# A change to a kernel

A Trainium2 kernel in Tile. Each change is traced through the code before it is run; then its result is given, and at the end why.

## The inputs

From the reference program:

~~~python
D_MODEL = 1024
BATCH = 1
SEQ = 256
DEPTH = 1
DEC_BATCH = 1
DEC_SEQ = 1024
PAST_LEN = 128
BRANCH_WIDTH = D_MODEL // 2
N_BRANCH = 4
SSD_HEAD_DIM = 64
SSD_HEADS = BRANCH_WIDTH // SSD_HEAD_DIM
SSD_GROUPS = 2
SSD_STATE = 64
SSD_CONV = 5
SSD_CHUNK = 128
SSD_CONV_CH = BRANCH_WIDTH + 2 * SSD_GROUPS * SSD_STATE
POOL_WINDOWS = (2, 4, 8, 16)
POOL_GROUPS = 4
POOL_GROUP_DIM = BRANCH_WIDTH // POOL_GROUPS
SGU_CHUNK = 128
SGU_GROUPS = 4
SGU_GROUP_DIM = BRANCH_WIDTH // SGU_GROUPS
GLA_HEADS = 4
GLA_KEY_DIM = 64
GLA_VAL_DIM = BRANCH_WIDTH // GLA_HEADS
GLA_GATE_RANK = 16
GLA_GATE_NORMALIZER = 16.0
GLA_CHUNK = 64
D_FF = 4 * D_MODEL
RMS_EPS = 1e-6
COL_SIZES = (BRANCH_WIDTH, SSD_CONV_CH, 2 * SSD_HEADS,
             BRANCH_WIDTH,
             BRANCH_WIDTH, BRANCH_WIDTH,
             GLA_HEADS * GLA_KEY_DIM, GLA_HEADS * GLA_KEY_DIM,
             BRANCH_WIDTH, BRANCH_WIDTH, 2 * GLA_GATE_RANK,
             N_BRANCH * D_MODEL)
~~~

The reference program's inputs, by name, type and shape:

~~~text
x_prompt: float32 [1, 256, 1024]
x_sample: float32 [1, 1024, 1024]
norm_mix_pre: float32 [1, 1024]
w_in: float32 [1, 1024, 8496]
ssd_conv_w: float32 [1, 5, 768]
ssd_conv_b: float32 [1, 768]
ssd_a_log: float32 [1, 2, 8]
ssd_dt_bias: float32 [1, 2, 8]
ssd_d: float32 [1, 8]
ssd_norm: float32 [1, 512]
pool_w: float32 [1, 4, 128, 128]
pool_scale: float32 [1, 512]
sgu_norm: float32 [1, 512]
sgu_w: float32 [1, 4, 128, 128]
sgu_b: float32 [1, 4, 128]
gla_gate_w2: float32 [1, 2, 16, 256]
gla_gate_b: float32 [1, 2, 256]
gla_norm: float32 [1, 512]
w_branch: float32 [1, 4, 512, 1024]
w_out: float32 [1, 1024, 1024]
norm_mix_post: float32 [1, 1024]
norm_ffn_pre: float32 [1, 1024]
w_ff1: float32 [1, 1024, 4096]
w_ff2: float32 [1, 4096, 1024]
norm_ffn_post: float32 [1, 1024]
~~~

## The kernel

This version passes the check below. Parts that the changes do not touch are left out, as marked.

~~~python
from contextlib import ExitStack
import numpy as np
import concourse.bass as bass
import concourse.tile as tile
from concourse import mybir
from concourse._compat import with_exitstack
F32 = mybir.dt.float32
F32R = mybir.dt.float32r
U32 = mybir.dt.uint32
AF = mybir.ActivationFunctionType
ALU = mybir.AluOpType
AX = mybir.AxisListType
D = 1024
NTOK = 1280
NT = 10
CH = ((0, 256), (256, 512), (768, 512))
CT = ((0, 2), (2, 4), (6, 4))
SEQS = ((0, 2), (2, 10))
EPS = 1e-6
# ... lines 20 to 25 stand in the diff
               ("pool_scale", 4), ("gla_b", 4), ("gla_norm", 4)):
    SMALL[_n] = (_off, _w)
    _off += _w
NSMALL = _off
ROWS = {}
_off = 0
for _n, _w in (("mix_pre", 1024), ("mix_post", 1024), ("ffn_pre", 1024), ("ffn_post", 1024),
               ("ssd_norm", 512), ("sgu_norm", 512), ("sgu_b", 512)):
    ROWS[_n] = (_off, _w)
    _off += _w
NROWS = _off
Z_U = 0
XBC_U = Z_U + 8
MISC_U = XBC_U + 12
Q_U = MISC_U + 2
K_U = Q_U + 4
V_U = K_U + 4
R_U = V_U + 8
SV_U = R_U + 8
SU_U = SV_U + 8
PL_U = SU_U + 8
GATE_U = PL_U + 8
BR_U = GATE_U + 64
# ... lines 49 to 53 left out
def encoder_kernel(ctx, tc, x, wu, small, rows, w2, sguw, poolw, consts, y):
    nc = tc.nc
    PS = bass.MemoryType.PSUM
    PE, ACT, DVE, POOL, SP = nc.tensor, nc.scalar, nc.vector, nc.gpsimd, nc.sync
    def pool(name, bufs=1, **kw):
        return tc.alloc_tile_pool(name=name, bufs=bufs, reuse_waits="tile", **kw)
    dram = ctx.enter_context(tc.tile_pool(name="dram", bufs=1, space=bass.MemoryType.DRAM))
# ... lines 61 to 65 left out
    def mm_ps():
        return pmm.tile([128, 512], F32, tag="mm", name="mm", bufs=4)
    def mx_ps():
        return pmx.tile([128, 512], F32, tag="mx", name="mx", bufs=4)
    cst = cp.tile([128, 4, 128], F32, name="cst")
    SP.dma_start(out=cst, in_=consts)
    ident, maskf, maskb, ones = (cst[:, i, :] for i in range(4))
    sm = cp.tile([128, NSMALL], F32, name="sm")
    SP.dma_start(out=sm, in_=small)
    mh = cp.tile([128, 16], F32, name="mh")
    POOL.memset(mh, -0.5)
    def smv(name):
        o, w = SMALL[name]
        return sm[:, o:o + w]
# ... lines 80 to 82 left out
    def rstd_of(p, ss, n, count, eps, name):
        ms = p.tile([128, n], F32, tag=name + "ms", name=name + "ms", bufs=2)
        DVE.tensor_scalar(out=ms, in0=ss, scalar1=1.0 / count, scalar2=eps, op0=ALU.mult, op1=ALU.add)
        rs = p.tile([128, n], F32, tag=name + "rs", name=name + "rs", bufs=2)
        POOL.tensor_tensor(out=rs, in0=ms, in1=mh[:, 0:n], op=ALU.pow)
        return rs
    def wload(u):
        raw = wp.tile([128, 512], F32, tag="raw", name="raw", bufs=3)
        SP.dma_start(out=raw, in_=wu[u])
        hi = wp.tile([128, 512], F32R, tag="w", name="whi", bufs=16)
        lo = wp.tile([128, 512], F32R, tag="w", name="wlo", bufs=16)
        ACT.copy(out=hi, in_=raw)
        DVE.tensor_tensor(out=lo, in0=raw, in1=hi.bitcast(F32), op=ALU.subtract)
        return hi, lo
    class WA:
        def __init__(self, u0, nk):
            self.nk = nk
            self.u = [wload(u0 + i) for i in range(nk // 4)]
        def get(self, p, k):
            return self.u[k // 4][p][:, (k % 4) * 128:(k % 4 + 1) * 128]
    class WB:
        def __init__(self, u0, nk):
            self.nk = nk
            self.u = [wload(u0 + i) for i in range(nk)]
        def get(self, p, k):
            return self.u[k][p]
    PASSES = ((0, 0), (0, 1), (1, 0))
    def gemm_a(ps, w, act, c, n):
        j, last = 0, 3 * w.nk - 1
        for k in range(w.nk):
            for a, b in PASSES:
                PE.matmul(ps[:, :n], w.get(a, k), act.rhs(b, k, c), start=j == 0, stop=j == last)
                j += 1
    def gemm_b(ps, w, act, t):
        j, last = 0, 3 * w.nk - 1
        for k in range(w.nk):
            for a, b in PASSES:
                PE.matmul(ps, act.lhs(b, k, t), w.get(a, k), start=j == 0, stop=j == last)
                j += 1
    class Acts:
        def __init__(self, name):
            self.t = []
            for p in "hl":
                self.t.append([hp.tile([128, 8, 256], F32R, tag="h8", name=name + p + "0", bufs=10)] +
                              [hp.tile([128, 4, 512], F32R, tag="h8", name=f"{name}{p}{c}{g}", bufs=10)
                               for c in (1, 2) for g in (0, 1)])
        def rhs(self, p, k, c):
            if c == 0:
                return self.t[p][0][:, k, :]
            return self.t[p][2 * c - 1 + k // 4][:, k % 4, :]
        def lhs(self, p, k, t):
            c = 0 if t < 2 else 1 if t < 6 else 2
            o = (t - CT[c][0]) * 128
            return self.rhs(p, k, c)[:, o:o + 128]
        def put(self, p, g, t):
            c = 0 if t < 2 else 1 if t < 6 else 2
            o = (t - CT[c][0]) * 128
# ... lines 140 to 142 left out
    def transpose_in(act, src, t):
        for g in range(2):
            tp = mx_ps()
            for i in range(4):
                k = 4 * g + i
                PE.transpose(tp[:, i * 128:(i + 1) * 128], src[:, k * 128:(k + 1) * 128], ident)
            tp3 = tp.rearrange("p (a b) -> p a b", a=4)
            ACT.copy(out=act.put(0, g, t), in_=tp3)
            DVE.tensor_tensor(out=act.put(1, g, t), in0=tp3, in1=act.put(0, g, t).bitcast(F32), op=ALU.subtract)
    brd = [[dram.tile([4, 128, NTOK], F32, name=f"br{n}{p}") for p in "hl"] for n in range(4)]
    ev = pool("ev")
    hT = Acts("hT")
    p0 = pool("p0")
    g0 = p0.tile([128, D], F32, name="g0")
    SP.dma_start(out=g0, in_=row("mix_pre"))
    for t in range(NT):
        xt = p0.tile([128, D], F32, name="xt", bufs=3)
        SP.dma_start(out=xt, in_=x[t * 128:(t + 1) * 128, :])
        xn = p0.tile([128, D], F32, name="xn", bufs=2)
        ss = p0.tile([128, 1], F32, name="ss", bufs=2)
        ACT.activation(out=xn, in_=xt, func=AF.Square, accum_out=ss)
        rs = rstd_of(p0, ss, 1, D, EPS, "n0")
# ... lines 165 to 181 stand in the diff
    stb = sk.tile([128, NT, 256], F32, name="stb")
    cwh = sk.tile([128, 36], F32, name="cwh")
    ACT.mul(out=cwh, in_=sm[:, 0:36], mul=0.5)
    sv = pool("sv")
    w = WA(MISC_U, 8)
    misc = sv.tile([64, NTOK], F32, name="misc")
    for c, (c0, n) in enumerate(CH):
        ps = mm_ps()
        gemm_a(ps, w, hT, c, n)
        ACT.copy(out=misc[:, c0:c0 + n], in_=ps[0:64, :n])
    def s4(name):
# ... lines 193 to 195 left out
    tp = mx_ps()
    for t in range(NT):
        PE.transpose(tp[:, t * 16:(t + 1) * 16], misc[32:48, t * 128:(t + 1) * 128], ident[32:48, 32:48])
    dtx, dt, dtt, dtu = s4("dtx"), s4("dt"), s4("dtt"), s4("dtu")
    for d in range(2):
        DVE.tensor_tensor(out=dtx[:, d], in0=tp[:, :160].rearrange("p (t e h) -> p e t h", t=NT, e=2)[:, d],
                          in1=smv("dt_bias")[:, 8 * d:8 * d + 8].unsqueeze(1).to_broadcast([128, NT, 8]), op=ALU.add)
    fx, fd, ft, fu = flat(dtx), flat(dt), flat(dtt), flat(dtu)
    ACT.activation(out=ft, in_=fx, func=AF.Abs)
    ACT.activation(out=ft, in_=ft, func=AF.Exp, scale=-1.0)
    DVE.tensor_scalar(out=fu, in0=ft, scalar1=1.0, scalar2=None, op0=ALU.add)
    ACT.activation(out=fd, in_=fu, func=AF.Ln)
    DVE.scalar_tensor_tensor(out=fd, in0=fx, scalar=0.0, in1=fd, op0=ALU.max, op1=ALU.add)
    DVE.scalar_tensor_tensor(out=ft, in0=fu, scalar=-1.0, in1=ft, op0=ALU.add, op1=ALU.subtract)
    DVE.reciprocal(out=fu, in_=fu)
    DVE.tensor_tensor(out=ft, in0=ft, in1=fu, op=ALU.mult)
    DVE.tensor_tensor(out=fd, in0=fd, in1=ft, op=ALU.subtract)
    ea = sk.tile([128, 16], F32, name="ea")
    ACT.activation(out=ea, in_=smv("a_log"), func=AF.Exp)
    for d in range(2):
        DVE.scalar_tensor_tensor(out=dtx[:, d], in0=dt[:, d], scalar=-1.0,
                                 in1=ea[:, 8 * d:8 * d + 8].unsqueeze(1).to_broadcast([128, NT, 8]),
                                 op0=ALU.mult, op1=ALU.mult)
    ps = mx_ps()
    PE.matmul(ps[:, 0:80], maskf, fx[:, 0:80], start=True, stop=True)
    PE.matmul(ps[:, 80:160], maskb, fx[:, 80:160], start=True, stop=True)
    PE.matmul(ps[:, 160:320], ones, fx, start=True, stop=True)
    acs, sdt, eacs = s4("acs"), dtt, dtu
    fa = flat(acs)
    ACT.copy(out=fa, in_=ps[:, 0:160])
    DVE.tensor_tensor(out=flat(sdt), in0=ps[:, 160:320], in1=fa, op=ALU.subtract)
    ACT.activation(out=flat(sdt), in_=flat(sdt), func=AF.Exp)
    DVE.tensor_tensor(out=flat(sdt), in0=flat(sdt), in1=fd, op=ALU.mult)
    ACT.activation(out=flat(eacs), in_=fa, func=AF.Exp)
    dec = sk.tile([128, 2, NT, 4], F32, name="dec")
# ... lines 231 to 235 left out
    for d in range(2):
        tp = mx_ps()
        PE.transpose(tp[0:80, 0:128], fa[:, 80 * d:80 * d + 80], ident)
        at = sk.tile([80, 128], F32, name="at", bufs=2)
        ACT.copy(out=at, in_=tp[0:80, 0:128])
        SP.dma_start(out=acsd[d].rearrange("t (h b) -> (t h) b", h=8), in_=at)
    def v8(a):
        return a.rearrange("p (h q) -> p h q", h=8)
    def bc8(a, n=64):
        return a.unsqueeze(2).to_broadcast([128, a.shape[1], n])
    def padt(t):
        return t * 128 if t < 2 else t * 128 + 4
    L = NTOK + 4
    xcm = [None] * 4
    for i in (4, 5, 0, 1, 2, 3):
        w = WA(XBC_U + 2 * i, 8)
        pad = sv.tile([128, NTOK + 8], F32, name="pad", bufs=2)
        for a, b in ((0, 2), (258, 262), (1286, 1288)):
            POOL.memset(pad[:, a:b], 0.0)
        for c, (c0, n) in enumerate(CH):
            ps = mm_ps()
            gemm_a(ps, w, hT, c, n)
            o = 2 + c0 if c == 0 else 6 + c0
            ACT.copy(out=pad[:, o:o + n], in_=ps[:, :n])
        acc = bc_cm[i - 4] if i >= 4 else sv.tile([128, L], F32, name="xcm", bufs=4)
        DVE.tensor_scalar(out=acc, in0=pad[:, 0:L], scalar1=cwh[:, 5 * i:5 * i + 1], scalar2=cwh[:, 30 + i:31 + i],
                          op0=ALU.mult, op1=ALU.add)
        for k in range(1, 5):
            DVE.scalar_tensor_tensor(out=acc, in0=pad[:, k:k + L], scalar=cwh[:, 5 * i + k:5 * i + k + 1], in1=acc,
                                     op0=ALU.mult, op1=ALU.add)
        ACT.activation(out=pad[:, 0:L], in_=acc, func=AF.Tanh)
        DVE.scalar_tensor_tensor(out=acc, in0=pad[:, 0:L], scalar=1.0, in1=acc, op0=ALU.add, op1=ALU.mult)
        if i < 4:
            xcm[i] = acc
        elif i == 4:
            for c, (t0, n) in enumerate(CT):
                tp = mx_ps()
                for q in range(n):
                    PE.transpose(tp[:, q * 128:(q + 1) * 128], acc[:, padt(t0 + q):padt(t0 + q) + 128], ident)
                ACT.copy(out=b_tm[:, t0:t0 + n, :].rearrange("p a b -> p (a b)"), in_=tp[:, :n * 128])
    def chunk_state(ps, xs, d, t, p):
        sx = p.tile([128, 512], F32, name="sx", bufs=1)
        DVE.tensor_tensor(out=v8(sx), in0=v8(xs), in1=bc8(sdt[:, d, t, :]), op=ALU.mult)
        for g in range(2):
            PE.matmul(ps[64 * g:64 * g + 64, 0:256], b_tm[:, t, 64 * g:64 * g + 64], sx[:, 256 * g:256 * g + 256],
# ... lines 281 to 301 stand in the diff
    SP.dma_start(out=w2t, in_=w2)
    gkd = [dram.tile([128, NTOK], F32, name=f"gkd{h}") for h in range(4)]
    for hh in range(4):
        g1 = sv.tile([128, NTOK], F32, tag="pad", name="g1", bufs=2)
        g2 = sv.tile([128, NTOK], F32, tag="pad", name="g2", bufs=2)
        gb = smv("gla_b")[:, hh:hh + 1]
        for c, (c0, n) in enumerate(CH):
            ps = mx_ps()
# ... lines 310 to 315 stand in the diff
        SP.dma_start(out=gkd[hh], in_=g1)
    sv.release()
# ... lines 318 to 326 stand in the diff
        E = []
        for d in range(2):
# ... lines 329 to 335 stand in the diff
            r = slice(64 * g, 64 * g + 64)
            ps = mx_ps()
            PE.matmul(ps[:, 0:128], bc_cm[0][r, p0t:p0t + 128], bc_cm[1][r, p0t:p0t + 128], start=True, stop=True)
            cb.append(ps)
        xd = []
        for d in range(2):
            cbm = sp.tile([128, 2, 128], F32, name="cbm", bufs=2)
            for g in range(2):
                DVE.tensor_tensor(out=cbm[:, g, :], in0=cb[g][:, 0:128], in1=(maskf, maskb)[d], op=ALU.mult)
            for h in range(8):
                eh = E[d][:, 128 * h:128 * h + 128]
                ACT.activation(out=eh, in_=eh, func=AF.Relu, scale=-1.0, bias=acs[:, d, t, h:h + 1])
            ACT.activation(out=E[d], in_=E[d], func=AF.Exp, scale=-1.0)
# ... lines 349 to 365 stand in the diff
        for g in range(2):
            r = slice(64 * g, 64 * g + 64)
# ... lines 368 to 374 stand in the diff
                              in1=eacs[:, d0:d0 + nd, t, 4 * g:4 * g + 4].unsqueeze(3).to_broadcast([128, nd, 4, 64]))
            for d in dirs:
                DVE.tensor_tensor(out=yt[:, cols], in0=yt[:, cols], in1=y2[:, 256 * d:256 * d + 256], op=ALU.add)
        if t < s1 - 1:
            ps = mx_ps()
            chunk_state(ps, xs, 0, t, sp)
            nf = sp.tile([128, 256], F32, name="rf", bufs=2)
# ... lines 382 to 390 stand in the diff
            ACT.activation(out=y2[:, 256 * g:256 * g + 256], in_=yt[:, 256 * g:256 * g + 256], func=AF.Square,
                           accum_out=ss[:, g:g + 1])
        rs = rstd_of(sp, ss, 2, 256, 4 * EPS, "ny")
# ... lines 394 to 399 stand in the diff
        bh = ev.tile([128, 512], F32R, tag="bo", name="bh", bufs=3)
        bl = ev.tile([128, 512], F32R, tag="bo", name="bl", bufs=3)
        ACT.copy(out=bh, in_=tp)
        DVE.tensor_tensor(out=bl, in0=tp, in1=bh.bitcast(F32), op=ALU.subtract)
# ... lines 404 to 436 stand in the diff
    reset = gp.tile([128, NT, 128], F32, name="reset")
    POOL.memset(reset, 1.0)
    POOL.memset(reset[0:64, :, 0:1], 0.0)
    POOL.memset(reset[64:128, :, 127:128], 0.0)
    rsf = reset.rearrange("p a b -> p (a b)")
    def bcl(a, n):
        return a.unsqueeze(2).to_broadcast([a.shape[0], a.shape[1], n])
    low = gp.tile([128, 128], F32, name="low")
# ... lines 445 to 451 stand in the diff
        g2 = gp.tile([128, NT, 128], F32, name="g2", bufs=1)
        f1, f2 = (a.rearrange("p a b -> p (a b)") for a in (g1, g2))
        SP.dma_start(out=f1, in_=gkd[hh])
        for dst, src in ((qt, qd), (kt, kd)):
            for b in range(2):
                SP.dma_start(out=dst[64 * b:64 * b + 64].rearrange("p a b -> p (a b)"),
                             in_=src[hh // 2][64 * (hh % 2):64 * (hh % 2) + 64, :])
        DVE.tensor_tensor_scan(out=f2[0:64], data0=rsf[0:64], data1=f1[0:64], initial=0.0, op0=ALU.mult, op1=ALU.add)
        DVE.tensor_tensor_scan(out=f2[64:128, ::-1], data0=rsf[64:128, ::-1], data1=f1[64:128, ::-1], initial=0.0,
                               op0=ALU.mult, op1=ALU.add)
        mid = gp.tile([128, NT], F32, name="mid", bufs=2)
        lst = gp.tile([128, NT], F32, name="lst", bufs=2)
        for b, (m, l) in enumerate(((63, 127), (64, 0))):
            r = slice(64 * b, 64 * b + 64)
            DVE.tensor_copy(out=mid[r], in_=g2[r, :, m])
            DVE.tensor_copy(out=lst[r], in_=g2[r, :, l])
        DVE.tensor_tensor(out=g2, in0=g2, in1=bcl(mid, 128), op=ALU.subtract)
        elm = gp.tile([128, NT], F32, name="elm", bufs=2)
        DVE.tensor_tensor(out=elm, in0=lst, in1=mid, op=ALU.subtract)
        for a in (mid, lst, elm):
            ACT.activation(out=a, in_=a, func=AF.Exp, scale=1.0 / 16)
        ACT.activation(out=f1, in_=f2, func=AF.Exp, scale=1.0 / 16)
# ... lines 474 to 494 stand in the diff
                order = list(range(s0, s1)) if d == 0 else list(range(s1 - 1, s0 - 1, -1))
                for a, b in zip(order[:-2], order[1:-1]):
                    DVE.scalar_tensor_tensor(out=sa[r, b, :], in0=sa[r, a, :], scalar=lst[r, b:b + 1], in1=sa[r, b, :],
                                             op0=ALU.mult, op1=ALU.add)
        ri = gp.tile([128, NT, 128], F32, name="ri", bufs=1)
        for s0, s1 in SEQS:
            POOL.memset(ri[0:64, s0, :], 0.0)
            POOL.memset(ri[64:128, s1 - 1, :], 0.0)
# ... lines 503 to 577 stand in the diff
    snb = up.tile([128, 512], F32, name="snb")
    SP.dma_start(out=snb, in_=row("sgu_norm"))
    sbb = up.tile([128, 512], F32, name="sbb")
    SP.dma_start(out=sbb, in_=row("sgu_b"))
    mixd = [dram.tile([128, 4, 128], F32, name=f"mixd{t}") for t in range(NT)]
    for t in range(NT):
        a = up.tile([128, 512], F32, name="va", bufs=2)
        SP.dma_start(out=a, in_=svd[t])
        jk = up.tile([128, 512], F32, name="jk", bufs=2)
        ss = up.tile([128, 1], F32, name="ssv", bufs=2)
# ... lines 588 to 593 stand in the diff
        mt = up.tile([128, 512], F32, name="mt", bufs=2)
        DVE.tensor_tensor(out=mt, in0=ps, in1=sbb, op=ALU.add)
        SP.dma_start(out=mixd[t], in_=mt.rearrange("p (g b) -> p g b", g=4))
    def branch_out(n_b, k, c0, n, src, scale):
        bh = ev.tile([128, 512], F32R, tag="bo", name="bh", bufs=3)
        bl = ev.tile([128, 512], F32R, tag="bo", name="bl", bufs=3)
        ACT.activation(out=bh[:, :n], in_=src, func=AF.Copy, scale=scale)
        DVE.scalar_tensor_tensor(out=bl[:, :n], in0=src, scalar=scale, in1=bh[:, :n].bitcast(F32),
                                 op0=ALU.mult, op1=ALU.subtract)
        for p, b in enumerate((bh, bl)):
            SP.dma_start(out=brd[n_b][p][k, :, c0:c0 + n], in_=b[:, :n].bitcast(F32))
# ... lines 605 to 611 stand in the diff
            DVE.tensor_tensor(out=mt[:, :n], in0=mt[:, :n], in1=a[:, :n], op=ALU.mult)
            branch_out(2, g, c0, n, mt[:, :n], 0.5)
    pw = up.tile([128, 4, 128], F32, name="pw")
    SP.dma_start(out=pw, in_=poolw)
    PL = NTOK + 32
    for g in range(4):
        win = 2 << g
        half = win // 2
        pad = up.tile([128, PL], F32, name="ppad", bufs=2)
        for a, b in ((0, 8), (264, 280), (1304, 1312)):
# ... lines 622 to 628 stand in the diff
            ln -= step
            DVE.tensor_tensor(out=s[:, :ln], in0=src[:, :ln], in1=src[:, step:step + ln], op=ALU.add)
            src, step = s, 2 * step
        for a0, n in ((8, 256), (280, 1024)):
            for pos in list(range(half)) + list(range(n - half + 1, n)):
                cnt = min(pos + half - 1, n - 1) - max(pos - half, 0) + 1
                j = a0 + pos - half
# ... lines 636 to 658 stand in the diff
    merged = mp.tile([128, 8, NTOK], F32, name="merged")
    gt = pool("gt")
    for j, n_b in enumerate(ORDER):
        br = [[gt.tile([128, NTOK], F32R, name=f"bt{p}{k}") for k in range(4)] for p in range(2)]
        for k in range(4):
            for p in range(2):
                SP.dma_start(out=br[p][k].bitcast(F32), in_=brd[n_b][p][k])
        class BrAct:
            def rhs(self, p, k, c):
                return br[p][k][:, CH[c][0]:CH[c][0] + CH[c][1]]
        def gate(d):
            if n_b not in EARLY:
                w = WA(GATE_U + 16 * n_b + 2 * d, 8)
            ths = []
            for c, (c0, n) in enumerate(CH):
                if d % 2:
                    th = wp.tile([128, 512], F32, tag="w", name="gth", bufs=16)
# ... lines 676 to 682 stand in the diff
                    ACT.activation(out=th[:, :n], in_=ps[:, :n], func=AF.Tanh, scale=0.5)
                ths.append(th)
            return ths
        nxt = gate(0)
        for d in range(8):
            ths = nxt
            wb = WA(BR_U + 8 * n_b + d, 4)
            if d < 7:
                nxt = gate(d + 1)
            for c, (c0, n) in enumerate(CH):
                ps = mm_ps()
                gemm_a(ps, wb, BrAct(), c, n)
                dst = merged[:, d, c0:c0 + n]
                th = ths[c][:, :n]
                if j == 0:
                    DVE.scalar_tensor_tensor(out=dst, in0=th, scalar=1.0, in1=ps[:, :n], op0=ALU.add, op1=ALU.mult)
                else:
                    DVE.scalar_tensor_tensor(out=th, in0=th, scalar=1.0, in1=ps[:, :n], op0=ALU.add, op1=ALU.mult)
                    DVE.tensor_tensor(out=dst, in0=dst, in1=th, op=ALU.add)
    gt.release()
    op = pool("op")
    h2T = Acts("h2T")
    mod = [dram.tile([128, 512], F32, name=f"mod{t}") for t in range(NT)]
    x2d = [dram.tile([128, D], F32, name=f"x2d{t}") for t in range(NT)]
    gpost = op.tile([128, D], F32, name="gpost")
    SP.dma_start(out=gpost, in_=row("mix_post"))
    sq0 = op.tile([128, NT], F32, name="sq0")
    gpre = op.tile([128, D], F32, name="gpre")
    SP.dma_start(out=gpre, in_=row("ffn_pre"))
    for half in range(2):
        w = WB(OUT_U + 8 * half, 8)
        for t in range(NT):
# ... lines 715 to 717 left out
            ACT.mul(out=sh, in_=m, mul=0.5)
            DVE.scalar_tensor_tensor(out=sl, in0=m, scalar=0.5, in1=sh.bitcast(F32), op0=ALU.mult, op1=ALU.subtract)
            class SpAct:
                def lhs(self, p, k, t):
                    return (sh, sl)[p][:, k, :]
            ps = mm_ps()
            gemm_b(ps, w, SpAct(), t)
# ... lines 725 to 733 left out
            xt = op.tile([128, D], F32, name="oxt", bufs=2)
            SP.dma_start(out=xt, in_=x[t * 128:(t + 1) * 128, :])
            ht = op.tile([128, D], F32, name="oht", bufs=2)
            ss = op.tile([128, 1], F32, name="oss", bufs=2)
            ACT.activation(out=ht[:, 0:512], in_=ps, func=AF.Square, accum_out=ss)
            DVE.tensor_tensor(out=ht[:, 512:1024], in0=ps, in1=gh, op=ALU.mult)
            s1 = op.tile([128, 1], F32, name="os1", bufs=2)
            DVE.tensor_tensor(out=s1, in0=ss, in1=sq0[:, t:t + 1], op=ALU.add)
            rs = rstd_of(op, s1, 1, D, EPS, "op")
# ... lines 743 to 748 left out
            rs = rstd_of(op, s2, 1, D, EPS, "oq")
# ... lines 750 to 756 left out
    SP.dma_start(out=gfin, in_=row("ffn_post"))
    hid, fin = {}, {}
    def ffn1(f):
        w = WA(FF1_U + 2 * f, 8)
        hh = fp.tile([128, NTOK], F32R, name="hidh", bufs=3)
        hl = fp.tile([128, NTOK], F32R, name="hidl", bufs=3)
        for c, (c0, n) in enumerate(CH):
# ... lines 764 to 771 left out
    def ffn2(fs, first, last):
        ws = [[wload(FF2_U + 2 * f + e) for e in range(2)] for f in fs]
        for t in range(NT):
            for e in range(2):
# ... lines 776 to 781 left out
                dst = acc[t][:, 512 * e:512 * e + 512]
# ... lines 783 to 786 left out
                if last:
                    if e == 0:
                        xt = fp.tile([128, D], F32, name="fx", bufs=2)
# ... lines 790 to 795 left out
    def finish(t):
        xt = fin[t][0]
        ss = fin[t][1]
        s1 = fp.tile([128, 1], F32, name="fs1", bufs=2)
        DVE.tensor_tensor(out=s1, in0=ss[:, 0:1], in1=ss[:, 1:2], op=ALU.add)
        rs = rstd_of(fp, s1, 1, D, EPS, "fn")
# ... lines 802 to 808 left out
    nxt = 0
# ... lines 810 to 879 left out
def kernel(**inputs):
# ... lines 881 to 884 left out
    for name, a in _layout({k: np.asarray(v) for k, v in inputs.items()}).items():
        a = np.ascontiguousarray(a)
        arrays[f"in_{name}_dram"] = a
        args.append(nc.dram_tensor(f"in_{name}_dram", a.shape, mybir.dt.from_np(a.dtype), kind="ExternalInput").ap())
    args.append(nc.dram_tensor("out_0_dram", (NTOK, D), F32, kind="ExternalOutput").ap())
# ... lines 890 to 894 left out
~~~

## The check

Each version is built for the chip and then run in the instruction-level simulator with its race detector on. The run must end, and the outputs must be finite and agree with the reference within bounds. A version can fail by a data race, a semaphore race, a deadlock, NaN or inf, wrong values, a read of memory that it has not written, or a refusal by the build. The simulator fills memory that was never written with NaN and refuses most reads of bytes that still belong to an earlier tile. Tile gives a tile its slot at its first write; tiles of one tag take their slots in the order in which the code first writes them, while other ready work may be reordered; a deadlock over slots is found when the kernel is built. The race detector takes semaphore waits and drains, with what follows from them, as order. Queue order serves between TensorE's matmuls and transposes, except in the row-tile case below; on another engine it does not order a compute instruction's write after an earlier compute instruction's read, whatever the distance. It also counts as data races, when nothing orders them, two engines on one PSUM bank and 32-partition quadrant, reads included; two matmuls from different row tiles of one tiling mode into one bank and quadrant; and two Pool instructions in which different Q7 cores both read or both write the same 16 partitions, the cores being counted from each operand's start partition. A wait on an engine's compute instruction covers its earlier compute instructions. Most reads of SBUF or PSUM bytes last written under another tensor's name are refused, padding included.

## Change 1, to the kernel above

~~~diff
--- before.py
+++ after.py
@@ -20,6 +20,11 @@
 DFF = 4096
 TCKW = dict(schedule_with_timeline_sim=True)
 EARLY = (0,)
+ORDER = (0, 2, 1, 3)
+GK_FILL = 2
+SSD_FILL = (4, 5)
+GLA_FILL = (1.5, 5, 2, 4, 2)
+SGU_FILL = (2, 4)
 SMALL = {}
 _off = 0
 for _n, _w in (("conv_w", 30), ("conv_b", 6), ("dt_bias", 16), ("a_log", 16), ("ssd_d", 8),
@@ -165,17 +170,93 @@
         DVE.scalar_tensor_tensor(out=xn, in0=xt, scalar=rs, in1=g0, op0=ALU.mult, op1=ALU.mult)
         transpose_in(hT, xn, t)
     p0.release()
-    zd = [dram.tile([128, 512], F32, name=f"zd{t}") for t in range(NT)]
+    def halves(ps, w, n, mm):
+        j, last = 0, 3 * w.nk - 1
+        for k in range(w.nk):
+            for a, b in PASSES:
+                mm(ps, w, a, b, k, j == 0, j == last)
+                j += 1
+            if k % 2:
+                yield 6 * n / 2400.0
+    def stream_a(w, evac):
+        for c, (c0, n) in enumerate(CH):
+            ps = mm_ps()
+            yield from halves(ps, w, n, lambda ps, w, a, b, k, st, sp: PE.matmul(
+                ps[:, :n], w.get(a, k), hT.rhs(b, k, c), start=st, stop=sp))
+            evac(ps, c, c0, n)
+    def stream_b(w, evac):
+        for t in range(NT):
+            ps = mm_ps()
+            yield from halves(ps, w, 512, lambda ps, w, a, b, k, st, sp: PE.matmul(
+                ps, hT.lhs(b, k, t), w.get(a, k), start=st, stop=sp))
+            evac(ps, t)
+    def scratch(name, n):
+        return [dram.tile([128, 512], F32, name=f"{name}{i}") for i in range(n)]
+    zd, vd, rd, svd = (scratch(nm, NT) for nm in ("zd", "vd", "rd", "svd"))
+    qd, kd = ([dram.tile([128, NTOK], F32, name=f"{nm}{i}") for i in range(2)] for nm in "qk")
+    sud, pld = ([scratch(f"{nm}{g}", 3) for g in range(4)] for nm in ("sud", "pld"))
+    gtd = [[scratch(f"gtd{n}{d}", 3) for d in range(8)] for n in EARLY]
+    def ev1(name):
+        return ev.tile([128, 512], F32, tag="e1", name=name, bufs=3)
+    def scaled(ps, n, mul):
+        e = ev1("se")
+        ACT.mul(out=e[:, :n], in_=ps[:, :n], mul=mul)
+        return e
     def silu2(ps, n):
-        th = ev.tile([128, 512], F32, tag="e1", name="th", bufs=3)
+        th = ev1("th")
         ACT.activation(out=th[:, :n], in_=ps[:, :n], func=AF.Tanh, scale=0.5)
         DVE.scalar_tensor_tensor(out=th[:, :n], in0=th[:, :n], scalar=1.0, in1=ps[:, :n], op0=ALU.add, op1=ALU.mult)
         return th
+    def gelu2(ps, n):
+        a = ev1("ga")
+        ACT.activation(out=a[:, :n], in_=ps[:, :n], func=AF.Square, scale=float(np.sqrt(0.044715)))
+        DVE.scalar_tensor_tensor(out=a[:, :n], in0=a[:, :n], scalar=1.0, in1=ps[:, :n], op0=ALU.add, op1=ALU.mult)
+        ACT.activation(out=a[:, :n], in_=a[:, :n], func=AF.Tanh, scale=float(np.sqrt(2.0 / np.pi)))
+        DVE.scalar_tensor_tensor(out=a[:, :n], in0=a[:, :n], scalar=1.0, in1=ps[:, :n], op0=ALU.add, op1=ALU.mult)
+        return a
+    def tanh_half(ps, n):
+        th = ev1("gt")
+        ACT.activation(out=th[:, :n], in_=ps[:, :n], func=AF.Tanh, scale=0.5)
+        return th
+    tasks = []
+    for dst, u0, mul in ((qd, Q_U, 0.125), (kd, K_U, 1.0)):
+        for i in range(2):
+            tasks.append((stream_a, WA, u0 + 2 * i, lambda ps, c, c0, n, d=dst[i], mul=mul: SP.dma_start(
+                out=d[:, c0:c0 + n], in_=scaled(ps, n, mul)[:, :n])))
+    tasks.append((stream_b, WB, V_U, lambda ps, t: SP.dma_start(out=vd[t], in_=scaled(ps, 512, 1.0))))
+    tasks.append((stream_b, WB, R_U, lambda ps, t: SP.dma_start(out=rd[t], in_=silu2(ps, 512))))
+    tasks.append((stream_b, WB, SV_U, lambda ps, t: SP.dma_start(out=svd[t], in_=gelu2(ps, 512))))
+    for dsts, u0, f in ((sud, SU_U, gelu2), (pld, PL_U, lambda ps, n: scaled(ps, n, 1.0))):
+        for g in range(4):
+            tasks.append((stream_a, WA, u0 + 2 * g, lambda ps, c, c0, n, d=dsts[g], f=f: SP.dma_start(
+                out=d[c][:, :n], in_=f(ps, n)[:, :n])))
+    for i, n_b in enumerate(EARLY):
+        for q in range(8):
+            tasks.append((stream_a, WA, GATE_U + 16 * n_b + 2 * q, lambda ps, c, c0, n, d=gtd[i][q]: SP.dma_start(
+                out=d[c][:, :n], in_=tanh_half(ps, n)[:, :n])))
+    def stream():
+        w = tasks[0][1](tasks[0][2], 8)
+        for i, (kind, load, u0, evac) in enumerate(tasks):
+            nw = None
+            for q, cost in enumerate(kind(w, evac)):
+                if q == 3 and i + 1 < len(tasks):
+                    nw = tasks[i + 1][1](tasks[i + 1][2], 8)
+                yield cost
+            w = nw
+    pieces = stream()
+    def fill(us):
+        while us > 0:
+            cost = next(pieces, None)
+            if cost is None:
+                return
+            us -= cost
     w = WB(Z_U, 8)
     for t in range(NT):
         ps = mm_ps()
         gemm_b(ps, w, hT, t)
         SP.dma_start(out=zd[t], in_=silu2(ps, 512))
+    order = ctx.enter_context(ExitStack())
+    order.enter_context(tc.manual_schedule(engines={mybir.EngineType.PE}))
     sk = pool("sk")
     bc_cm = [sk.tile([128, NTOK + 4], F32, name=f"bccm{i}") for i in range(2)]
     b_tm = sk.tile([128, NT, 128], F32, name="b_tm")
@@ -281,21 +362,32 @@
                       start=True, stop=True)
     def v4(a):
         return a.rearrange("p (h q) -> p h q", h=4)
-    xsd = [dram.tile([128, 512], F32, name=f"xsd{t}") for t in range(NT)]
-    for t in range(NT):
+    xsd = scratch("xsd", NT)
+    def token_major(t):
         tp = mx_ps()
         for i in range(4):
             PE.transpose(tp[:, i * 128:(i + 1) * 128], xcm[i][:, padt(t):padt(t) + 128], ident)
         xt = sv.tile([128, 512], F32, name="xst", bufs=2)
         ACT.copy(out=xt, in_=tp)
         SP.dma_start(out=xsd[t], in_=xt)
+        return xt
+    def back_state(t, xt):
         if t not in (0, 2):
             ps = mx_ps()
             chunk_state(ps, xt, 1, t, sv)
             ACT.copy(out=stb[:, t], in_=ps[:, 0:256])
+    fill(8)
+    prev = None
+    for t in list(range(NT - 1, -1, -1)):
+        xt = token_major(t)
+        fill(2)
+        if prev:
+            back_state(*prev)
+        prev = t, xt
+    back_state(*prev)
     for s0, s1 in SEQS:
         for a, b in zip(range(s1 - 1, s0 + 1, -1), range(s1 - 2, s0, -1)):
-            tmp = sv.tile([128, 256], F32, name="rtmp", bufs=2)
+            tmp = sv.tile([128, 256], F32, name="rtmp", bufs=1)
             DVE.tensor_tensor(out=v4(tmp), in0=v4(stb[:, a]), in1=bc8(dec[:, 1, b, :]), op=ALU.mult)
             DVE.tensor_tensor(out=stb[:, b], in0=stb[:, b], in1=tmp, op=ALU.add)
     w2t = sv.tile([32, 512], F32, name="w2t")
@@ -310,6 +402,7 @@
             PE.matmul(ps[:, :n], w2t[:, 128 * hh:128 * hh + 128], misc[0:32, c0:c0 + n], start=True, stop=True)
             ACT.activation(out=g2[:, c0:c0 + n], in_=ps[:, :n], func=AF.Abs, bias=gb)
             DVE.tensor_scalar(out=g1[:, c0:c0 + n], in0=ps[:, :n], scalar1=gb, scalar2=0.0, op0=ALU.add, op1=ALU.min)
+        fill(GK_FILL)
         ACT.activation(out=g2, in_=g2, func=AF.Exp, scale=-1.0)
         ACT.activation(out=g2, in_=g2, func=AF.Ln, bias=1.0)
         DVE.tensor_tensor(out=g1, in0=g1, in1=g2, op=ALU.subtract)
@@ -318,9 +411,9 @@
     sp = pool("sp")
     gnb = sp.tile([128, 512], F32, name="gnb")
     SP.dma_start(out=gnb, in_=row("ssd_norm"))
-    rf = None
-    for t in range(NT):
-        s0, s1 = SEQS[0] if t < 2 else SEQS[1]
+    ssd = {}
+    rf = [None]
+    def ssd_a(t):
         p0t = padt(t)
         xs = sp.tile([128, 512], F32, name="xs", bufs=2)
         SP.dma_start(out=xs, in_=xsd[t])
@@ -329,7 +422,7 @@
             e = sp.tile([128, 1024], F32, name="E", bufs=4)
             SP.dma_start(out=e, in_=acsd[d][t].partition_broadcast(128))
             E.append(e)
-        zt = sp.tile([128, 512], F32, name="zt", bufs=1)
+        zt = sp.tile([128, 512], F32, name="zt", bufs=2)
         SP.dma_start(out=zt, in_=zd[t])
         cb = []
         for g in range(2):
@@ -349,17 +442,22 @@
             DVE.tensor_tensor(out=E[d].rearrange("p (g h b) -> p g h b", g=2, h=4), op=ALU.mult,
                               in0=E[d].rearrange("p (g h b) -> p g h b", g=2, h=4),
                               in1=cbm.unsqueeze(2).to_broadcast([128, 2, 4, 128]))
-            q = sp.tile([128, 512], F32, name="xd", bufs=2)
+            q = sp.tile([128, 512], F32, name="xd", bufs=3)
             DVE.tensor_tensor(out=v8(q), in0=v8(xs), in1=bc8(dt[:, d, t, :]), op=ALU.mult)
             xd.append(q)
+        yt = sp.tile([128, 512], F32, name="yt", bufs=2)
+        DVE.tensor_tensor(out=v8(yt), in0=v8(xs), in1=bc8(smv("ssd_d")), op=ALU.mult)
+        ssd[t] = E, xd, xs, zt, yt
+    def ssd_b(t):
+        s0, s1 = SEQS[0] if t < 2 else SEQS[1]
+        p0t = padt(t)
+        E, xd, xs, zt, yt = ssd[t]
         yd = mx_ps()
         for h in range(8):
             for d in range(2):
                 PE.matmul(yd[:, 64 * h:64 * h + 64], E[d][:, 128 * h:128 * h + 128], xd[d][:, 64 * h:64 * h + 64],
                           start=d == 0, stop=d == 1)
-        yt = sp.tile([128, 512], F32, name="yt", bufs=2)
         y2 = sp.tile([128, 512], F32, name="y2", bufs=2)
-        DVE.tensor_tensor(out=v8(yt), in0=v8(xs), in1=bc8(smv("ssd_d")), op=ALU.mult)
         DVE.tensor_tensor(out=yt, in0=yd, in1=yt, op=ALU.add)
         dirs = [d for d in range(2) if s0 <= t + 2 * d - 1 < s1]
         d0, nd = dirs[0], len(dirs)
@@ -368,7 +466,7 @@
             cols = slice(256 * g, 256 * g + 256)
             yo = mx_ps()
             for d in dirs:
-                PE.matmul(yo[:, 256 * d:256 * d + 256], bc_cm[1][r, p0t:p0t + 128], rf[r] if d == 0 else stb[r, t + 1],
+                PE.matmul(yo[:, 256 * d:256 * d + 256], bc_cm[1][r, p0t:p0t + 128], rf[0][r] if d == 0 else stb[r, t + 1],
                           start=True, stop=True)
             v = [a[:, 256 * d0:256 * (d0 + nd)].rearrange("p (d h q) -> p d h q", d=nd, h=4) for a in (y2, yo)]
             DVE.tensor_tensor(out=v[0], in0=v[1], op=ALU.mult,
@@ -382,9 +480,9 @@
             if t == s0:
                 ACT.copy(out=nf, in_=ps[:, 0:256])
             else:
-                DVE.tensor_tensor(out=v4(nf), in0=v4(rf), in1=bc8(dec[:, 0, t, :]), op=ALU.mult)
+                DVE.tensor_tensor(out=v4(nf), in0=v4(rf[0]), in1=bc8(dec[:, 0, t, :]), op=ALU.mult)
                 DVE.tensor_tensor(out=nf, in0=nf, in1=ps[:, 0:256], op=ALU.add)
-            rf = nf
+            rf[0] = nf
         DVE.tensor_tensor(out=yt, in0=yt, in1=zt, op=ALU.mult)
         ss = sp.tile([128, 2], F32, name="ssy", bufs=2)
         for g in range(2):
@@ -394,6 +492,8 @@
         for g in range(2):
             DVE.scalar_tensor_tensor(out=yt[:, 256 * g:256 * g + 256], in0=yt[:, 256 * g:256 * g + 256],
                                      scalar=rs[:, g:g + 1], in1=gnb[:, 256 * g:256 * g + 256], op0=ALU.mult, op1=ALU.mult)
+    def ssd_c(t):
+        yt = ssd.pop(t)[-1]
         tp = mx_ps()
         for i in range(4):
             PE.transpose(tp[:, 128 * i:128 * i + 128], yt[:, 128 * i:128 * i + 128], ident)
@@ -404,33 +504,17 @@
         for p, b in enumerate((bh, bl)):
             SP.dma_start(out=brd[0][p][:, :, t * 128:t * 128 + 128].rearrange("k p t -> p k t"),
                          in_=b.bitcast(F32).rearrange("p (k t) -> p k t", k=4))
+    for t in range(NT + 2):
+        if t < NT:
+            ssd_a(t)
+        fill(SSD_FILL[0])
+        if 1 <= t <= NT:
+            ssd_b(t - 1)
+        fill(SSD_FILL[1])
+        if t >= 2:
+            ssd_c(t - 2)
     sp.release()
     sk.release()
-    qd = [dram.tile([128, NTOK], F32, name=f"qd{i}") for i in range(2)]
-    kd = [dram.tile([128, NTOK], F32, name=f"kd{i}") for i in range(2)]
-    for dst, u0, scale in ((qd, Q_U, 0.125), (kd, K_U, 1.0)):
-        for i in range(2):
-            w = WA(u0 + 2 * i, 8)
-            for c, (c0, n) in enumerate(CH):
-                ps = mm_ps()
-                gemm_a(ps, w, hT, c, n)
-                e = ev.tile([128, 512], F32, tag="e1", name="qe", bufs=3)
-                ACT.mul(out=e[:, :n], in_=ps[:, :n], mul=scale)
-                SP.dma_start(out=dst[i][:, c0:c0 + n], in_=e[:, :n])
-    vd = [dram.tile([128, 512], F32, name=f"vd{t}") for t in range(NT)]
-    rd = [dram.tile([128, 512], F32, name=f"rd{t}") for t in range(NT)]
-    w = WB(V_U, 8)
-    for t in range(NT):
-        ps = mm_ps()
-        gemm_b(ps, w, hT, t)
-        e = ev.tile([128, 512], F32, tag="e1", name="ve", bufs=3)
-        ACT.copy(out=e, in_=ps)
-        SP.dma_start(out=vd[t], in_=e)
-    w = WB(R_U, 8)
-    for t in range(NT):
-        ps = mm_ps()
-        gemm_b(ps, w, hT, t)
-        SP.dma_start(out=rd[t], in_=silu2(ps, 512))
     gp = pool("gp")
     gnh = gp.tile([128, 4], F32, name="gnh")
     ACT.mul(out=gnh, in_=smv("gla_norm"), mul=0.5)
@@ -445,7 +529,8 @@
     DVE.tensor_tensor(out=low, in0=maskb, in1=ident, op=ALU.subtract)
     dbl = gp.tile([128, 128], F32, name="dbl")
     DVE.tensor_scalar(out=dbl, in0=ident, scalar1=1.0, scalar2=None, op0=ALU.add)
-    for hh in range(4):
+    gla = {}
+    def gla_a(hh):
         qt = gp.tile([128, NT, 128], F32, name="qt", bufs=2)
         kt = gp.tile([128, NT, 128], F32, name="kt", bufs=2)
         g1 = gp.tile([128, NT, 128], F32, name="g1", bufs=1)
@@ -474,21 +559,25 @@
         ACT.activation(out=f2, in_=f2, func=AF.Exp, scale=-1.0 / 16)
         DVE.tensor_tensor(out=qt, in0=qt, in1=g1, op=ALU.mult)
         DVE.tensor_tensor(out=kt, in0=kt, in1=g2, op=ALU.mult)
+        return qt, kt, mid, lst, elm
+    def gla_b(hh, nxt):
+        qt, kt, mid, lst, elm = nxt
         vt = gp.tile([128, NT, 128], F32, name="vt", bufs=2)
         for t in range(NT):
             SP.dma_start(out=vt[:, t, :], in_=vd[t][:, 128 * hh:128 * hh + 128])
         sa = gp.tile([128, NT, 128], F32, name="sa", bufs=1)
+        ktms = []
         for c, (t0, n) in enumerate(CT):
             tp = mx_ps()
             for i in range(n):
                 PE.transpose(tp[:, 128 * i:128 * i + 128], kt[:, t0 + i, :], ident)
             ktm = gp.tile([128, 512], F32, name="ktm", bufs=2)
             ACT.copy(out=ktm[:, :128 * n], in_=tp[:, :128 * n])
-            ps = mx_ps()
-            for i in range(n):
-                PE.matmul(ps[:, 128 * i:128 * i + 128], ktm[:, 128 * i:128 * i + 128], vt[:, t0 + i, :], start=True, stop=True)
-            DVE.tensor_tensor(out=sa[:, t0:t0 + n, :], in0=ps[:, :128 * n].rearrange("p (a b) -> p a b", a=n),
-                              in1=bcl(elm[:, t0:t0 + n], 128), op=ALU.mult)
+            ktms.append(ktm)
+            if c:
+                gla_state(c - 1, ktms, vt, sa, elm)
+            fill(GLA_FILL[0])
+        gla_state(2, ktms, vt, sa, elm)
         for s0, s1 in SEQS:
             for d in range(2):
                 r = slice(64 * d, 64 * d + 64)
@@ -503,75 +592,82 @@
             DVE.tensor_tensor(out=ri[0:64, s0 + 1:s1, :], in0=sa[0:64, s0:s1 - 1, :], in1=bcl(mid[0:64, s0 + 1:s1], 128), op=ALU.mult)
             DVE.tensor_tensor(out=ri[64:128, s0:s1 - 1, :], in0=sa[64:128, s0 + 1:s1, :], in1=bcl(mid[64:128, s0:s1 - 1], 128),
                               op=ALU.mult)
-        for c, (t0, n) in enumerate(CT):
-            m = 128 * n
-            rt = gp.tile([128, 4, 128], F32, name="rt", bufs=2)
+        gla[hh] = qt, kt, vt, ri
+    def gla_state(c, ktms, vt, sa, elm):
+        t0, n = CT[c]
+        ps = mx_ps()
+        for i in range(n):
+            PE.matmul(ps[:, 128 * i:128 * i + 128], ktms[c][:, 128 * i:128 * i + 128], vt[:, t0 + i, :], start=True, stop=True)
+        DVE.tensor_tensor(out=sa[:, t0:t0 + n, :], in0=ps[:, :128 * n].rearrange("p (a b) -> p a b", a=n),
+                          in1=bcl(elm[:, t0:t0 + n], 128), op=ALU.mult)
+    def gla_att(hh, c):
+        qt, kt = gla[hh][:2]
+        t0, n = CT[c]
+        m = 128 * n
+        aps = []
+        for d in range(2):
+            ps = mx_ps()
+            r = slice(64 * d, 64 * d + 64)
             for i in range(n):
-                SP.dma_start(out=rt[:, i, :], in_=rd[t0 + i][:, 128 * hh:128 * hh + 128])
-            aps = []
-            for d in range(2):
-                ps = mx_ps()
-                r = slice(64 * d, 64 * d + 64)
-                for i in range(n):
-                    PE.matmul(ps[:, 128 * i:128 * i + 128], kt[r, t0 + i, :], qt[r, t0 + i, :], start=True, stop=True)
-                aps.append(ps[:, :m].rearrange("p (a b) -> p a b", a=n))
-            att = gp.tile([128, 4, 128], F32, name="att", bufs=2)[:, :n]
-            ACT.copy(out=att, in_=aps[0])
-            DVE.copy_predicated(out=att, mask=low.bitcast(U32).unsqueeze(1).to_broadcast([128, n, 128]), data=aps[1])
-            DVE.tensor_tensor(out=att, in0=att, in1=dbl.unsqueeze(1).to_broadcast([128, n, 128]), op=ALU.mult)
-            ps = mx_ps()
-            for i in range(n):
-                o = ps[:, 128 * i:128 * i + 128]
-                PE.matmul(o, att[:, i, :], vt[:, t0 + i, :], start=True, stop=False)
-                PE.matmul(o, qt[:, t0 + i, :], ri[:, t0 + i, :], start=False, stop=True)
-            ss = gp.tile([128, 4], F32, name="sso", bufs=2)
-            o1 = gp.tile([128, 4, 128], F32, name="o1", bufs=2)
-            for i in range(n):
-                ACT.activation(out=o1[:, i, :], in_=ps[:, 128 * i:128 * i + 128], func=AF.Square, accum_out=ss[:, i:i + 1])
-            rs = rstd_of(gp, ss[:, :n], n, 128, EPS, f"no{n}")
-            for i in range(n):
-                DVE.scalar_tensor_tensor(out=o1[:, i, :], in0=ps[:, 128 * i:128 * i + 128], scalar=rs[:, i:i + 1],
-                                         in1=rt[:, i, :], op0=ALU.mult, op1=ALU.mult)
-            tp = mx_ps()
-            for i in range(n):
-                PE.transpose(tp[:, 128 * i:128 * i + 128], o1[:, i, :], ident)
-            bh = ev.tile([128, 512], F32R, tag="bo", name="bh", bufs=3)
-            bl = ev.tile([128, 512], F32R, tag="bo", name="bl", bufs=3)
-            ACT.activation(out=bh[:, :m], in_=tp[:, :m], func=AF.Copy, scale=gnh[:, hh:hh + 1])
-            DVE.scalar_tensor_tensor(out=bl[:, :m], in0=tp[:, :m], scalar=gnh[:, hh:hh + 1], in1=bh[:, :m].bitcast(F32),
-                                     op0=ALU.mult, op1=ALU.subtract)
-            for p, b in enumerate((bh, bl)):
-                SP.dma_start(out=brd[3][p][hh, :, 128 * t0:128 * t0 + m], in_=b[:, :m].bitcast(F32))
+                PE.matmul(ps[:, 128 * i:128 * i + 128], kt[r, t0 + i, :], qt[r, t0 + i, :], start=True, stop=True)
+            aps.append(ps[:, :m].rearrange("p (a b) -> p a b", a=n))
+        att = gp.tile([128, 4, 128], F32, name="att", bufs=2)[:, :n]
+        ACT.copy(out=att, in_=aps[0])
+        DVE.copy_predicated(out=att, mask=low.bitcast(U32).unsqueeze(1).to_broadcast([128, n, 128]), data=aps[1])
+        DVE.tensor_tensor(out=att, in0=att, in1=dbl.unsqueeze(1).to_broadcast([128, n, 128]), op=ALU.mult)
+        return att
+    def gla_out(hh, c, att):
+        qt, kt, vt, ri = gla[hh]
+        t0, n = CT[c]
+        rt = gp.tile([128, 4, 128], F32, name="rt", bufs=2)
+        for i in range(n):
+            SP.dma_start(out=rt[:, i, :], in_=rd[t0 + i][:, 128 * hh:128 * hh + 128])
+        ps = mx_ps()
+        for i in range(n):
+            o = ps[:, 128 * i:128 * i + 128]
+            PE.matmul(o, att[:, i, :], vt[:, t0 + i, :], start=True, stop=False)
+            PE.matmul(o, qt[:, t0 + i, :], ri[:, t0 + i, :], start=False, stop=True)
+        ss = gp.tile([128, 4], F32, name="sso", bufs=2)
+        o1 = gp.tile([128, 4, 128], F32, name="o1", bufs=2)
+        for i in range(n):
+            ACT.activation(out=o1[:, i, :], in_=ps[:, 128 * i:128 * i + 128], func=AF.Square, accum_out=ss[:, i:i + 1])
+        rs = rstd_of(gp, ss[:, :n], n, 128, EPS, f"no{n}")
+        for i in range(n):
+            DVE.scalar_tensor_tensor(out=o1[:, i, :], in0=ps[:, 128 * i:128 * i + 128], scalar=rs[:, i:i + 1],
+                                     in1=rt[:, i, :], op0=ALU.mult, op1=ALU.mult)
+        return o1
+    def gla_store(hh, c, o1):
+        t0, n = CT[c]
+        m = 128 * n
+        tp = mx_ps()
+        for i in range(n):
+            PE.transpose(tp[:, 128 * i:128 * i + 128], o1[:, i, :], ident)
+        bh = ev.tile([128, 512], F32R, tag="bo", name="bh", bufs=3)
+        bl = ev.tile([128, 512], F32R, tag="bo", name="bl", bufs=3)
+        ACT.activation(out=bh[:, :m], in_=tp[:, :m], func=AF.Copy, scale=gnh[:, hh:hh + 1])
+        DVE.scalar_tensor_tensor(out=bl[:, :m], in0=tp[:, :m], scalar=gnh[:, hh:hh + 1], in1=bh[:, :m].bitcast(F32),
+                                 op0=ALU.mult, op1=ALU.subtract)
+        for p, b in enumerate((bh, bl)):
+            SP.dma_start(out=brd[3][p][hh, :, 128 * t0:128 * t0 + m], in_=b[:, :m].bitcast(F32))
+    nxt = gla_a(0)
+    fill(GLA_FILL[1])
+    for hh in range(4):
+        gla_b(hh, nxt)
+        if hh < 3:
+            nxt = gla_a(hh + 1)
+        outs = []
+        att = gla_att(hh, 0)
+        fill(GLA_FILL[2])
+        for c in range(3):
+            a2 = gla_att(hh, c + 1) if c < 2 else None
+            outs.append(gla_out(hh, c, att))
+            att = a2
+            fill(GLA_FILL[3])
+            if c:
+                gla_store(hh, c - 1, outs[c - 1])
+        fill(GLA_FILL[4])
+        gla_store(hh, 2, outs[2])
     gp.release()
-    def gelu2(ps, n):
-        a = ev.tile([128, 512], F32, tag="e1", name="ga", bufs=3)
-        ACT.activation(out=a[:, :n], in_=ps[:, :n], func=AF.Square, scale=float(np.sqrt(0.044715)))
-        DVE.scalar_tensor_tensor(out=a[:, :n], in0=a[:, :n], scalar=1.0, in1=ps[:, :n], op0=ALU.add, op1=ALU.mult)
-        ACT.activation(out=a[:, :n], in_=a[:, :n], func=AF.Tanh, scale=float(np.sqrt(2.0 / np.pi)))
-        DVE.scalar_tensor_tensor(out=a[:, :n], in0=a[:, :n], scalar=1.0, in1=ps[:, :n], op0=ALU.add, op1=ALU.mult)
-        return a
-    svd = [dram.tile([128, 512], F32, name=f"svd{t}") for t in range(NT)]
-    w = WB(SV_U, 8)
-    for t in range(NT):
-        ps = mm_ps()
-        gemm_b(ps, w, hT, t)
-        SP.dma_start(out=svd[t], in_=gelu2(ps, 512))
-    sud, pld = ([[dram.tile([128, n], F32, name=f"{nm}{g}{c}") for c, (c0, n) in enumerate(CH)] for g in range(4)]
-                for nm in ("sud", "pld"))
-    for g in range(4):
-        w = WA(SU_U + 2 * g, 8)
-        for c, (c0, n) in enumerate(CH):
-            ps = mm_ps()
-            gemm_a(ps, w, hT, c, n)
-            SP.dma_start(out=sud[g][c], in_=gelu2(ps, n)[:, :n])
-    for g in range(4):
-        w = WA(PL_U + 2 * g, 8)
-        for c, (c0, n) in enumerate(CH):
-            ps = mm_ps()
-            gemm_a(ps, w, hT, c, n)
-            e = ev.tile([128, 512], F32, tag="e1", name="pe", bufs=3)
-            ACT.copy(out=e[:, :n], in_=ps[:, :n])
-            SP.dma_start(out=pld[g][c], in_=e[:, :n])
     up = pool("up", side="right")
     wst = up.tile([128, 4, 128], F32, name="wst")
     SP.dma_start(out=wst, in_=sguw)
@@ -588,6 +684,7 @@
         ACT.activation(out=jk, in_=a, func=AF.Square, accum_out=ss)
         rs = rstd_of(up, ss, 1, 512, 4 * EPS, "nv")
         DVE.scalar_tensor_tensor(out=jk, in0=a, scalar=rs, in1=snb, op0=ALU.mult, op1=ALU.mult)
+        fill(SGU_FILL[0])
         ps = mx_ps()
         for g in range(4):
             PE.matmul(ps[:, 128 * g:128 * g + 128], jk[:, 128 * g:128 * g + 128], wst[:, g, :], start=True, stop=True)
@@ -605,7 +702,7 @@
     for g in range(4):
         for c, (c0, n) in enumerate(CH):
             a = up.tile([128, 512], F32, name="ua", bufs=2)
-            SP.dma_start(out=a[:, :n], in_=sud[g][c])
+            SP.dma_start(out=a[:, :n], in_=sud[g][c][:, :n])
             mt = up.tile([128, 512], F32, name="mt2", bufs=2)
             for i in range(n // 128):
                 SP.dma_start(out=mt[:, 128 * i:128 * i + 128], in_=mixd[c0 // 128 + i][:, g, :])
@@ -622,7 +719,7 @@
             POOL.memset(pad[:, a:b], 0.0)
         for c, (c0, n) in enumerate(CH):
             o = 8 + c0 if c == 0 else 24 + c0
-            SP.dma_start(out=pad[:, o:o + n], in_=pld[g][c])
+            SP.dma_start(out=pad[:, o:o + n], in_=pld[g][c][:, :n])
         s = up.tile([128, PL], F32, name="psum", bufs=2)
         src, ln, step = pad, PL, 1
         while step < win:
@@ -636,23 +733,14 @@
                 DVE.tensor_scalar(out=s[:, j:j + 1], in0=s[:, j:j + 1], scalar1=float(win) / cnt, scalar2=None, op0=ALU.mult)
             DVE.scalar_tensor_tensor(out=pad[:, a0:a0 + n], in0=s[:, a0 - half:a0 - half + n], scalar=1.0 / win,
                                      in1=pad[:, a0:a0 + n], op0=ALU.mult, op1=ALU.subtract)
+        fill(SGU_FILL[1])
         for c, (c0, n) in enumerate(CH):
             o = 8 + c0 if c == 0 else 24 + c0
             ps = mx_ps()
             PE.matmul(ps[:, :n], pw[:, g, :], pad[:, o:o + n], start=True, stop=True)
             branch_out(1, g, c0, n, ps[:, :n], smv("pool_scale")[:, g:g + 1])
-    ORDER = (0, 2, 1, 3)
-    gtd = {}
-    for n_b in EARLY:
-        for d in range(8):
-            w = WA(GATE_U + 16 * n_b + 2 * d, 8)
-            for c, (c0, n) in enumerate(CH):
-                ps = mm_ps()
-                gemm_a(ps, w, hT, c, n)
-                th = ev.tile([128, 512], F32, tag="e1", name="gt", bufs=3)
-                ACT.activation(out=th[:, :n], in_=ps[:, :n], func=AF.Tanh, scale=0.5)
-                gtd[n_b, d, c] = dram.tile([128, n], F32, name=f"gtd{n_b}{d}{c}")
-                SP.dma_start(out=gtd[n_b, d, c], in_=th[:, :n])
+    fill(1e9)
+    order.close()
     up.release()
     ev.release()
     mp = pool("mp", side="right")
@@ -676,7 +764,7 @@
                 else:
                     th = gt.tile([128, n], F32, name=f"gth{n}", bufs=1 if c == 0 else 3)
                 if n_b in EARLY:
-                    SP.dma_start(out=th[:, :n], in_=gtd[n_b, d, c])
+                    SP.dma_start(out=th[:, :n], in_=gtd[EARLY.index(n_b)][d][c][:, :n])
                 else:
                     ps = mm_ps()
                     gemm_a(ps, w, hT, c, n)
~~~

### Trace

1. Hunks, in order.
- Constants: `ORDER` and the fill budgets.
- Stream: generator `stream()` over `tasks`; DRAM scratch `zd, vd, rd, svd, qd, kd, sud, pld, gtd`; tag `e1` through `ev1`; tag `w`; PSUM tag `mm`. `manual_schedule` fixes PE order.
- Backward state: reversed loop, `xst` bufs 2, `rtmp` bufs 2 to 1. `fill(GK_FILL)` in the gate loop.
- SSD: split into `ssd_a/b/c`; `zt` bufs 1 to 2, `xd` bufs 2 to 3, `rf` as a list.
- GLA: split into `gla_a/b/state/att/out/store`; old projection loops removed.
- SGU, pool and gate: reads become `[:, :n]`; fills added; `fill(1e9)`; `order.close()`.

2. Are the lambdas bound correctly? `d=dst[i], mul=mul`, `d=dsts[g], f=f` and `d=gtd[i][q]` are defaults. `evac(ps, c, c0, n)` and `evac(ps, t)` match the argument counts. The matmul lambda in `stream_a` uses `c` and `n` while the same trip is suspended, so they hold. `order = list(...)` inside `gla_b` is local and does not disturb the outer `order`.

3. Are scratch bytes written before they are read? One yield costs 6n/2400: 0.64 for n=256, 1.28 for n=512. A `stream_a` task totals 2.56+5.12+5.12=12.8; a `stream_b` task totals 51.2. Cumulative ends: Q and K 51.2, V 102.4, R 153.6, SV 204.8, SU 256, PL 307.2, gates 409.6.
   Every fill overshoots to a multiple of 0.64 or 1.28. `fill(8)` gives at least 8.32; ten `fill(2)` at least 25.6; four GK fills at least 10.24. That is about 44 before SSD. The twelve SSD trips each give 5.12+5.12 inside `stream_b`, so about 166 at `gp`: Q, K, V and R are all past, evacuations included.

4. Continuing: `fill(5)` gives about 171. Head 0 adds 28.16 (about 199). Heads 1 to 3 add at least 24.32 each (3×1.92+2.56+3×4.48+2.56), so at least 272: `svd` and `sud` are complete. Ten SGU fills bring at least 298. `pld[0]` is done at 268.8, `pld[1]` at 281.6, `pld[2]` at 294.4. Before g=3, three `fill(4)` add at least 13.4, giving over 311 against 307.2. `gtd` is finished by `fill(1e9)`. The n=256 scratch tiles are half written, and readers take `[:, :n]` only. No unwritten read arises here.

5. Weight slots. `WB` takes 8×2=16 tiles of tag `w`, bufs 16. With V live (16 tiles), `nw` for R is loaded at q==3; its first writes wait until V's last `t`. PE needs R only after V's last matmul, so the wait points backwards in PE order. WA to WB: 4 held, 12 free, the last 4 wait for the WA's end. No cycle.

6. PSUM. An open `mm` group may be suspended across main-line matmuls, but every main-line tile after the XBC loop and before `fill(1e9)` is `mx`, and each tile is 128×512 fp32, a whole bank. The Trainium skill's PSUM page says a `first_mm` clears only its own bank and the quadrants it writes, so the suspended sums survive.

7. SSD slots, trip t=1. `xd` bufs 3: t=0 holds two, `q` of d=0 takes the third, and d=1 waits for `xd[0]` of t=0, read by `yd` in `ssd_b(0)`. PE reaches those matmuls after `cb(1)` and a fill, neither of which needs the waiting `q`. Same at t=5; at t=10 no `ssd_a` runs. Not a deadlock.
   `yt` bufs 2: `yt(2)` waits for `ssd_c(0)`'s transposes, which come after `ssd_b(1)`; `ssd_b(1)` needs `yt(1)`, already placed. `E` bufs 4 holds exactly two trips; `xs` and `zt` hold two. `rf[0]` is nf(t-1) when `yo` reads it, and t=2 restarts with the copy. All close.

8. GLA slots. `att` bufs 2: `gla_att(c+1)` precedes `gla_out(c)`, two live; att(2) waits for out(0), earlier in PE order. `o1` bufs 2: out(2) follows store(0). `ktm` bufs 2: the third follows `gla_state(0)`. `ri` and `sa` with bufs 1 are reused only after their head's readers. Closed.

9. Space. Two tags of `sp` grew, so does it still fit beside `sk`? Persistent bytes per partition: `h8` 10×8192=81920; `raw`+`w` 19×2048=38912; `ev` 6×2048=12288; `cst` 2048, `sm` 88×4=352, `mh` 64. Sum 135584.
   `sk`: `bccm` 2×5136=10272, `b_tm` 5120, `stb` 10240, `cwh` 144, `ea` 64, `dec` 320, `at` 1024, and five `s4` tiles of 640=3200. Sum 30384. The body of `s4` is left out; four of its five tiles (`dt`, `acs`, `sdt`, `eacs`) are used after `sv.release()`, so that helper likely draws on a pool outliving `sv`.

10. `sp` after the change: `gnb` 2048, `xs` 4096, `E` 16384, `zt` 4096, `cbm` 2048, `xd` 6144, `yt` 4096, `y2` 4096, `sx` 2048, `rf` 2048 = 47104. `ssy`, `nyms` and `nyrs` add at least 48: 47152.
   Total 135584+30384+47152=213120. The Trainium skill's SBUF page gives about 208 KiB usable after the descriptor scratch: 229376−16384=212992. The excess is 128 bytes, more with padding of the small tiles.

11. Does that limit agree with the passing code? Before the change `sp` was 4096 less: 209024. `sv` was 5120+10304+20544+4096+2048+2048+2048=46208, giving 212176. The later merge stage is 123296+40960 (`merged`)+40960 (`bt`)+7168 (`gth`)=212384. All lie under 212992, so the sums are consistent with it. `rtmp` saves 1024 only in `sv`, which is released before `sp` exists, so it does not help.

12. Weighing: dataflow, PE order, slots and fill budgets hold; the riskiest new read, `pld[3]`, is closed by the fills before it. The one place that does not close is the `sp` total, about 128 bytes over 208 KiB because of `zt` bufs=2 and `xd` bufs=3. The margin is small and rests on `s4` lying in `sk` and on the limit being exactly 208 KiB. The forecast is that the build refuses the kernel for lack of SBUF space, with a pass as the alternative.

Verdict before the run: the build refuses it (chance of passing: 42 in 100).

### Result

The version was refused by the build.

~~~text
ValueError: Not enough space for pool "sp" with 46.1875 kb per partition, max_allocated=0 in MemoryType.SB. There was 45.71875 kb per partition left
  Pool allocated at kernel.py:64
  line 979, in kernel: encoder_kernel(tc, *args)
  line 905, in encoder_kernel: p.release()
~~~

## Trying a fix

Step 10 found it: with `zt` bufs=2 and `xd` bufs=3, pool `sp` needs 46.1875 kb against 45.71875 kb left, 480 bytes over. Halving `cbm` frees 1024 bytes and keeps the cross-trip buffers of `ssd_a` and `ssd_b`.

~~~diff
--- before.py
+++ after.py
@@ -433,5 +433,5 @@
         xd = []
         for d in range(2):
-            cbm = sp.tile([128, 2, 128], F32, name="cbm", bufs=2)
+            cbm = sp.tile([128, 2, 128], F32, name="cbm", bufs=1)
             for g in range(2):
                 DVE.tensor_tensor(out=cbm[:, g, :], in0=cb[g][:, 0:128], in1=(maskf, maskb)[d], op=ALU.mult)
~~~

`sp` falls to 45.1875 kb, below the 45.71875 kb left. `cbm` is written and read only on `DVE` inside one `ssd_a`; its second write waits for the multiply of `E[0]`, which needs nothing later in PE order. Both `cb` banks stay held a little longer, without a cycle. `gp` and `up` keep their buffer counts. A slot deadlock or race in the new interleaving, hidden so far by the space error, is the main remaining risk. Chance of passing: 82 in 100.

The patched version passed the check.

The run confirms that 1024 bytes less in `sp` is enough, and that the deadlock or race feared in the forecast did not show; the patched version was not run on a chip.

The patch cures the fault and undoes no line of the change. It gives up the second `cbm` buffer: the `cbm` of d=1 can no longer be written before the multiply of `E[0]` has read the first. The slots of `zt` and `xd` stay as the change set them.

## Why change 1 failed

The build allocates each pool as a whole, so a pool's padded total must fit what the pools still open leave. The rule is the message's own. Before the change `sp` needed 43200 bytes and fitted; the two added [128, 512] F32 buffers, one of `zt` and one of `xd`, bring 4096. The saved `rtmp` buffer lies in `sv`, already freed by `sv.release()`.

On a chip. The build refuses this version, so no program exists and nothing reaches a chip.

The trace in hindsight. The forecast was right, by the true cause. Steps 9 and 10 decided it, though `s4` and other lines are left out and its pool was inferred.

Step 10, "at least 48: 47152": `ssy`, `nyms` and `nyrs` hold six slots, and at 32 bytes each they take 192, so `sp` is 47296. Step 10, "The excess is 128 bytes": it is 480. The trace left 212992−165968=47024 for `sp`; the message gives 46816, and the printed lines do not fully explain the missing 208.

Step 3, "The twelve SSD trips each give 5.12+5.12 inside `stream_b`": the first trip starts at 44.8, inside the last K task, which ends at 51.2. Its conclusion stands.

The result settles the doubt about space. The patched version, alike except for `cbm`, bears out the fills, slots and PE order in that run.

To carry over. When a change makes a pool larger, by `bufs`, a new tag or a wider tile, add up that pool in bytes, with small tiles at their padded slot size, against what the pools still open leave; a saving in an already released pool does not count.
